# A change to a kernel

A Trainium2 kernel in raw Bass. Each change is traced through the code before it is run; then its result is given, and at the end why.

## The inputs

From the reference program:

~~~python
D_MODEL = 2048
BATCH = 1
SEQ = 256
DEPTH = 1
MIX_WIDTH = D_MODEL
ATTN_WIDTH = MIX_WIDTH // 2
N_ATTN_HEADS = 8
HEAD_DIM = ATTN_WIDTH // N_ATTN_HEADS
ROT_DIM = HEAD_DIM // 4
ROPE_THETA = 500000.0
MOBA_BLOCK = 256
MOBA_TOPK = 3
Q_CHUNK = 32
REC_WIDTH = MIX_WIDTH - ATTN_WIDTH
N_REC_BLOCKS = 16
REC_BLOCK_DIM = REC_WIDTH // N_REC_BLOCKS
CONV_WIDTH = 4
RGLRU_C = 8.0
IN_COLS = 3 * ATTN_WIDTH + 2 * REC_WIDTH
D_FF = ((8 * D_MODEL // 3 + 127) // 128) * 128
FFN_HALF = 0.5
EPS = 1e-6
kernel_name = "macaron_moba_rglru_hybrid_layer"
_drawn_inputs = setup_inputs
def setup_inputs(seed: int = 0) -> dict:
    key = jax.random.key(seed)
    ks = jax.random.split(key, 32)
    f32 = jnp.float32
    L = DEPTH
    def nrm(k, shape, scale):
        return jax.random.normal(k, shape, f32) * scale
    def gain(k, n):
        return 1.0 + 0.05 * jax.random.normal(k, (L, n), f32)
    a0 = jax.random.uniform(ks[13], (L, REC_WIDTH), f32, 0.9, 0.999)
    return {
        "x": nrm(ks[0], (BATCH, SEQ, D_MODEL), 1.0),
        "ffn1_pre_g": gain(ks[1], D_MODEL),
        "ffn1_w_gate_up": nrm(ks[2], (L, D_MODEL, 2 * D_FF), D_MODEL ** -0.5),
        "ffn1_w_down": nrm(ks[3], (L, D_FF, D_MODEL), D_FF ** -0.5),
        "ffn1_post_g": gain(ks[4], D_MODEL),
        "mix_pre_g": gain(ks[5], D_MODEL),
        "w_in": nrm(ks[6], (L, D_MODEL, IN_COLS), D_MODEL ** -0.5),
        "conv_w": nrm(ks[7], (L, CONV_WIDTH, REC_WIDTH), CONV_WIDTH ** -0.5),
        "conv_b": nrm(ks[8], (L, REC_WIDTH), 0.01),
        "rg_w_a": nrm(ks[9], (L, N_REC_BLOCKS, REC_BLOCK_DIM, REC_BLOCK_DIM), REC_BLOCK_DIM ** -0.5),
        "rg_b_a": nrm(ks[10], (L, REC_WIDTH), 0.01),
        "rg_w_x": nrm(ks[11], (L, N_REC_BLOCKS, REC_BLOCK_DIM, REC_BLOCK_DIM), REC_BLOCK_DIM ** -0.5),
        "rg_b_x": nrm(ks[12], (L, REC_WIDTH), 0.01),
        "rg_lambda": jnp.log(a0) - jnp.log1p(-a0),
        "attn_out_g": gain(ks[14], ATTN_WIDTH),
        "rec_out_g": gain(ks[15], REC_WIDTH),
        "w_out": nrm(ks[16], (L, MIX_WIDTH, D_MODEL), MIX_WIDTH ** -0.5),
        "mix_post_g": gain(ks[17], D_MODEL),
        "ffn2_pre_g": gain(ks[18], D_MODEL),
        "ffn2_w_gate_up": nrm(ks[19], (L, D_MODEL, 2 * D_FF), D_MODEL ** -0.5),
        "ffn2_w_down": nrm(ks[20], (L, D_FF, D_MODEL), D_FF ** -0.5),
        "ffn2_post_g": gain(ks[21], D_MODEL),
    }
def setup_inputs(seed=0):
    import zlib
    import numpy as np
    out = dict(_drawn_inputs(seed))
    spreads = {}
    factors = {'conv_b': 3.109, 'rg_b_a': 42.243, 'rg_b_x': 26.089, 'ffn2_post_g': 3.493}
    for name, (base, spread) in spreads.items():
        noise = np.random.default_rng([zlib.crc32(name.encode()), seed]).standard_normal(out[name].shape)
        drawn = base * np.exp(spread * noise) if base else spread * noise
        out[name] = __import__('jax').numpy.asarray(drawn.astype(out[name].dtype))
    for name, factor in factors.items():
        out[name] = (out[name] * factor).astype(out[name].dtype)
    return out
~~~

## The kernel

This version passes the check below. Parts that the changes do not touch are left out, as marked.

~~~python
from contextlib import ExitStack
import numpy as np
import concourse.bass as bass
from concourse import mybir
from concourse.alu_op_type import AluOpType as ALU
ACT = mybir.ActivationFunctionType
AX = mybir.AxisListType
F32 = mybir.dt.float32
F32R = mybir.dt.float32r
P = 128
T = 256
D = 2048
KD = D // P
FF = ((8 * D // 3 + 127) // 128) * 128
KF = FF // P
HEADS = 8
REC_TILES = 8
PIECE = 8
DOWN_PIECES = -(-KF // PIECE)
# ... lines 20 to 22 left out
OUT_BANKS = (3, 4, 0, 1)
# ... lines 24 to 26 left out
OUT = ATT + 6 * HEADS
UP2 = OUT + 2 * KD
DOWN2 = UP2 + 4 * KF
END = DOWN2 + DOWN_PIECES * KD
G_UP1, G_DOWN1 = 0, KF
# ... lines 32 to 38 stand in the diff
    0, 16, 32, 48, 56, 64, 80, 96)
C_CONV_W, C_CONV_B, C_BA, C_BX, C_LAM, C_EPS = 112, 144, 152, 160, 168, 176
N_PARAM = 178
def tiles(eng, count, peel, unroll, tail=0):
    for n in range(peel):
        yield n, n
    rounds = (count - peel - tail) // unroll
    if rounds:
        with eng.Fori(0, rounds) as i:
            for r in range(unroll):
                yield i * unroll + (peel + r), peel + r
    for n in range(peel + rounds * unroll, count):
        yield n, n
def layer(nc, x, up1, down1, rec_in, att_in, out_w, up2, down2, params, gates, rope, consts, y):
    with ExitStack() as ctx:
        def sem(name):
            return ctx.enter_context(nc.semaphore(name))
        top = [(nc.sbuf_base + 63) // 64 * 64]
        def place(name, shape, dtype=F32, at=None):
            size = -(-4 * int(np.prod(shape[1:])) // 32) * 32
            offset = top[0] if at is None else at[0]
            if at is None:
                top[0] += size
            else:
                at[0] += size
            return nc.alloc_sbuf_tensor_at(name, shape, dtype, offset=offset)
# ... lines 65 to 69 left out
        param = place("channel_params", [P, N_PARAM])
        ones = place("ones", [P, P])
        pre_scale = place("pre_scale", [P, T])
        post_scale = place("post_scale", [P, T])
# ... lines 74 to 77 left out
        hidden_base = top[0]
        hidden = place("hidden_hi_lo", [P, KF, 2 * T], F32R)
        hidden_end = top[0]
        assert hidden_end <= nc.sbuf_usable_end
        at = [f_base]
        gate_w = place("gate_weights", [P, REC_TILES, 2, P], at=at)
        mask = place("causal_mask", [P, 3 * P], at=at)
        ident = place("identity", [P, P], at=at)
        rope_t = place("rope_tables", [32, 2, T], at=at)
        rope_tmp = place("rope_tmp", [32, 2, T], at=at)
        v_rows = place("v_rows", [P, 2, P], at=at)
        assert at[0] <= hidden_base
# ... lines 90 to 116 stand in the diff
        x_loaded = [sem(f"x_loaded{i}") for i in range(4)]
        raw_loaded = [sem(f"raw_loaded{i}") for i in range(SLOTS)]
        hi_done, lo_done, piece_used = sem("hi_done"), sem("lo_done"), sem("piece_used")
        bank_read, evacuated, scaled = sem("bank_read"), sem("evacuated"), sem("scaled")
        fin_add = sem("fin_add")
        silu_done, gated, h_hi, h_lo = sem("silu_done"), sem("gated"), sem("h_hi"), sem("h_lo")
        sq_done, sq_summed = sem("sq_done"), sem("sq_summed")
        norm_summed, norm_root, norm_ready = sem("norm_summed"), sem("norm_root"), sem("norm_ready")
        f_scaled, x_new, op_hi, op_lo = sem("f_scaled"), sem("x_new"), sem("op_hi"), sem("op_lo")
        x_squared, tree = sem("x_squared"), sem("tree")
        y_stored = sem("y_stored")
        pads_zero, conv0, conv_step, conv_done = sem("pads_zero"), sem("conv0"), sem("conv_step"), sem("conv_done")
        gr_squared, gelu_step, gelu_th, gelu_done = sem("gr_squared"), sem("gelu_step"), sem("gelu_th"), sem("gelu_done")
        gelu_mul, rec_den = sem("gelu_mul"), sem("rec_den")
        gatew_now, gates_done, gate_tanh, rec_step = sem("gatew_now"), sem("gates_done"), sem("gate_tanh"), sem("rec_step")
# ... lines 132 to 146 stand in the diff
        sq = scratch[:, 5 * T:6 * T]
        t3 = scratch[:, 0:3 * T].rearrange("p (i t) -> p i t", i=3)
        prob = scratch[:, 3 * T:3 * T + 3 * P]
        prob_t = scratch[:, 3 * T + 3 * P:3 * T + 6 * P]
        def both(ap, n=2):
            return ap.unsqueeze(1).to_broadcast([ap.shape[0], n, T])
        def size_of(n_static):
            for first in (DOWN1, DOWN2):
                if first <= n_static < first + DOWN_PIECES * KD:
                    j = (n_static - first) % DOWN_PIECES
                    return P * (min(KF, PIECE * (j + 1)) - PIECE * j)
# ... lines 158 to 165 stand in the diff
            def load(n, s, src):
                if s >= SLOTS:
                    sp.wait_ge(lo_done, n - (SLOTS - 1))
                sp.dma_start(raw[:, s % SLOTS, 0:size_of(s)], src).then_inc(raw_loaded[s % SLOTS], 16)
            def load_quad(w, base, between=lambda j: None):
                for j in range(8):
                    kh, i = divmod(j, 4)
                    load(base + j, base + j, w[i, :, kh * PIECE * P:(kh + 1) * PIECE * P])
# ... lines 174 to 187 left out
            def load_groups(w, base, count, per, peel, unroll, after=lambda i: None):
                for g, s in tiles(sp, count, peel, unroll):
                    if peel and s < 2:
                        continue
                    for kh in range(2):
                        for i in range(per):
                            j = kh * per + i
                            src = w[bass.ds(g * per + i, 1), :, kh * PIECE * P:(kh + 1) * PIECE * P]
# ... lines 196 to 199 left out
            def load_down(w, base):
                for d, s in tiles(sp, KD, 0, 2):
                    for j in range(DOWN_PIECES):
                        a = base + s * DOWN_PIECES + j
                        src = w[bass.ds(d, 1), :, j * PIECE * P:j * PIECE * P + size_of(a)]
# ... lines 205 to 225 left out
        def _(pe):
            def piece(n, s, bank, k0, moving, first, last, k_ready=None, one_half=False):
                pe.wait_ge(lo_done, n + 1)
                for kk in range(size_of(s) // P):
                    k = k0 + kk
                    if k_ready is not None:
                        k_ready(k)
                    cols = slice(kk * P, (kk + 1) * P)
                    if one_half:
                        nc.tensor.matmul(banks[:, bank, 0:T], w_hi[:, s % SLOTS, cols], moving[:, k, 0:T],
                                         start=first and kk == 0, stop=False)
                        nc.tensor.matmul(banks[:, bank, 0:T], w_hi[:, s % SLOTS, cols], moving[:, k, T:2 * T],
                                         start=False, stop=False)
                    else:
                        nc.tensor.matmul(banks[:, bank, :], w_hi[:, s % SLOTS, cols], moving[:, k, :],
                                         start=first and kk == 0, stop=False)
                    mm = nc.tensor.matmul(banks[:, bank, 0:T], w_lo[:, s % SLOTS, cols], moving[:, k, 0:T],
                                          start=False, stop=last and kk == size_of(s) // P - 1)
                mm.then_inc(piece_used, 1)
            def quad(base, first_bank, n_op):
# ... lines 246 to 258 left out
                for j in range(2 if n_op else 0, 8):
                    kh, i = divmod(j, 4)
                    piece(base + j, base + j, (first_bank + i) % 4, kh * PIECE, operand, kh == 0, kh == 1,
                          (lambda k: pe.wait_ge(op_lo, n_op + k + 1)) if i == 0 else None)
            def group(g, s, base, bank):
                for j in range(4):
                    kh, i = divmod(j, 2)
# ... lines 266 to 269 left out
            def post_sums(phase, g_last):
                pe.wait_ge(sq_summed, (KD - 1) * (phase + 1))
                nc.tensor.matmul(banks[:, 5, 0:T], ones[:, :], post_scale[:, :], start=True, stop=False)
                pe.wait_ge(bank_read, g_last + 1)
                nc.tensor.matmul(banks[:, 5, 0:T], ones[:, :], sq, start=False, stop=True).then_inc(norm_summed, 1)
            def ffn(up_base, down_base, g_up, g_down, norms, n_op, n_h):
# ... lines 276 to 281 left out
                for d, s in tiles(pe, KD, 4, 4, tail=1):
# ... lines 283 to 288 left out
                    for j in range(DOWN_PIECES):
                        a = down_base + s * DOWN_PIECES + j
                        ready = (lambda k: pe.wait_ge(h_lo, n_h + k + 1)) if s == 0 else None
# ... lines 292 to 306 left out
            for g, s in tiles(pe, REC_TILES, 4, 2):
                if s >= 2:
                    pe.wait_ge(evacuated, g + (G_REC - 1))
                    group(g, s, REC, 2 * ((s + 1) % 2))
                    gate_products(g - 2, s - 2)
            def scores(h, s):
# ... lines 313 to 318 left out
                nc.tensor.matmul(banks[:, 6, 0:P], q[:, 0:P], k[:, 0:P], start=True, stop=True)
                nc.tensor.matmul(banks[:, 6, P:2 * P], q[:, P:T], k[:, P:T], start=True, stop=True)
                nc.tensor.matmul(banks[:, 6, 2 * P:3 * P], q[:, P:T], k[:, 0:P], start=True, stop=True)\
                    .then_inc(scored, 1)
            def turn_v(h, s):
# ... lines 324 to 330 stand in the diff
            def turn_probs(h):
                pe.wait_ge(p_ready, h * 2 + 2)
                nc.tensor.transpose(banks[:, 6, 0:P], prob[:, 0:P], ident[:, :])
                nc.tensor.transpose(banks[:, 6, P:2 * P], prob[:, 2 * P:3 * P], ident[:, :])
                nc.tensor.transpose(banks[:, 6, 2 * P:3 * P], prob[:, P:2 * P], ident[:, :]).then_inc(p_turned, 1)
            def weighted_v(h):
                pe.wait_ge(v_copied, h + 1)
                pe.wait_ge(p_copied, h + 1)
                nc.tensor.matmul(banks[:, 7, T:2 * T], v_rows[:, 0, :], prob_t[:, 0:T], start=True, stop=False)
                nc.tensor.matmul(banks[:, 7, T + P:2 * T], v_rows[:, 1, :], prob_t[:, T:T + P],
                                 start=False, stop=True).then_inc(pv_done, 1)
            for h, s in tiles(pe, HEADS, 4, 2, tail=2):
                b0 = 3 * ((s + 1) % 2)
                if s >= 1:
                    pe.wait_ge(evacuated, h + (G_ATT - 1))
                else:
                    pe.wait_ge(evacuated, G_ATT - 1)
                for j in range(6):
                    kh, i = divmod(j, 3)
                    piece(h * 6 + (ATT + j), ATT + s * 6 + j, b0 + i, kh * PIECE, operand, kh == 0, kh == 1)
# ... lines 351 to 354 left out
                    if s >= 2 and j == 2:
                        weighted_v(h - 2)
                    if s >= 1 and j == 3:
                        scores(h - 1, s - 1)
                        turn_v(h - 1, s - 1)
# ... lines 360 to 400 stand in the diff
            def split_hi(n, s):
                act.wait_ge(raw_loaded[s % SLOTS], n * 4 + (16 - 4 * (s % SLOTS)))
                if s >= SLOTS:
                    act.wait_ge(piece_used, n - (SLOTS - 1))
                cols = slice(0, size_of(s))
                nc.scalar.copy(w_hi[:, s % SLOTS, cols], raw[:, s % SLOTS, cols]).then_inc(hi_done, 1)
            def right(pieces, e, bank, n, dst):
                act.wait_ge(piece_used, pieces)
                act.wait_ge(evacuated, e)
                nc.scalar.copy(dst, banks[:, bank:bank + n, T:2 * T]).then_inc(bank_read, 1)
# ... lines 411 to 415 left out
            def hidden_hi(n, n_h):
                act.wait_ge(gated, n + (n_h + 1))
                nc.scalar.copy(hidden[:, bass.ds(n, 1), 0:T].rearrange("p a t -> p (a t)"), sg).then_inc(h_hi, 1)
            def root(m, dst, scale, eps_col):
                act.wait_ge(norm_summed, m + 1)
# ... lines 421 to 427 stand in the diff
                                     ACT.Square).then_inc(sq_done, 1)
            def operand_hi(gain, updated):
                for k in range(KD):
                    if updated is None:
                        if k % 4 == 0:
                            split_hi(k // 4, k // 4)
# ... lines 434 to 438 left out
                    nc.scalar.mul(operand[:, k, 0:T], xs[:, k, :], param[:, gain + k:gain + k + 1]).then_inc(op_hi, 1)
            def x_squares(half):
                for c in (2 * half, 2 * half + 1):
                    nc.scalar.activation(squares[:, 4 * c:4 * c + 4, :], xs[:, 4 * c:4 * c + 4, :],
                                         ACT.Square).then_inc(x_squared, 1)
            def warm_sqrt(n):
                nc.scalar.activation(warm[:, n:n + 1], param[:, C_EPS:C_EPS + 1], ACT.Sqrt)
            def square_last(pieces, e, bank, phase):
                act.wait_ge(piece_used, pieces)
                act.wait_ge(sq_summed, (KD - 1) * (phase + 1))
                nc.scalar.activation(sq, banks[:, bank, 0:T], ACT.Square).then_inc(bank_read, 1)
# ... lines 450 to 539 left out
            for n, s in tiles(act, REC_TILES, 4, 2):
# ... lines 541 to 552 left out
                if s >= 1:
                    right(REC + 6 if s == 1 else n * 4 + REC, n + (G_REC - 1), 2 * (s % 2), 2, t2)
            def softmax_exp(h):
                act.wait_ge(softmax_step, 4 * h + 4)
                scale = P ** -0.5
                nc.scalar.activation(prob[:, 0:P], prob[:, 0:P], ACT.Exp, bias=stat[:, 2:3], scale=scale,
                                     accum_out=stat[:, 4:5]).then_inc(exp_done, 1)
                nc.scalar.activation(prob[:, P:3 * P], prob[:, P:3 * P], ACT.Exp, bias=stat[:, 3:4], scale=scale,
                                     accum_out=stat[:, 5:6]).then_inc(exp_done, 1)
            def copy_v(h):
                act.wait_ge(v_turned, h + 1)
                if h >= 1:
                    act.wait_ge(pv_done, h)
                nc.scalar.copy(v_rows[:, :, :].rearrange("p a t -> p (a t)"), banks[:, 7, 0:T]).then_inc(v_copied, 1)
# ... lines 567 to 581 stand in the diff
                nc.scalar.activation(tanh_la[:, :, :], tanh_la[:, :, :], ACT.Sqrt).then_inc(root_t, 1)
            def rec_square(j):
                act.wait_ge(rec_done, j + 1)
# ... lines 585 to 628 stand in the diff
                    if h == 3 and j == 0:
# ... lines 630 to 675 stand in the diff
            after_down(None, G_DOWN2, 2, 7, 4.0 / D, 1)
        @block.vector
        def _(dve):
            v = nc.vector
            def split_lo(n, s):
                dve.wait_ge(hi_done, n + 1)
                cols = slice(0, size_of(s))
                v.tensor_tensor(w_lo[:, s % SLOTS, cols], raw[:, s % SLOTS, cols],
                                w_hi[:, s % SLOTS, cols].bitcast(F32), ALU.subtract).then_inc(lo_done, 1)
            def add_halves(e, bank, n, src, dst):
                dve.wait_ge(bank_read, e + 1)
                v.tensor_tensor(dst, banks[:, bank:bank + n, 0:T], src, ALU.add).then_inc(evacuated, 1)
            def scale_tokens(e, ap, n):
                dve.wait_ge(evacuated, e + 1)
                v.tensor_tensor(ap, ap, both(pre_scale[:, :], n), ALU.mult).then_inc(scaled, 1)
            def gate_hidden(n, n_h):
                dve.wait_ge(silu_done, n + (n_h + 1))
                v.tensor_tensor(sg, sg, gu[:, 1, :], ALU.mult).then_inc(gated, 1)
# ... lines 694 to 699 left out
            def inverse(m, ap):
                dve.wait_ge(norm_root, m + 1)
                v.reciprocal(ap, ap).then_inc(norm_ready, 1)
            def add_square(d, s, n_sq):
                dve.wait_ge(sq_done, d + (n_sq + 1))
                if s == 0:
                    v.tensor_copy(post_scale[:, :], sq).then_inc(sq_summed, 1)
                else:
                    dve.wait_ge(sq_summed, d + n_sq)
                    v.tensor_tensor(post_scale[:, :], post_scale[:, :], sq, ALU.add).then_inc(sq_summed, 1)
# ... lines 710 to 768 left out
            def copy_last(e, bank):
                dve.wait_ge(bank_read, e + 1)
                v.tensor_copy(f[:, KD - 1, :], banks[:, bank, 0:T]).then_inc(evacuated, 1)
# ... lines 772 to 867 left out
            def softmax_max(h):
                dve.wait_ge(scored, h + 1)
                if h >= 1:
                    dve.wait_ge(p_turned, h)
                v.tensor_tensor(prob, banks[:, 6, 0:3 * P], mask[:, :], ALU.add).then_inc(softmax_step, 1)
                dve.wait_ge(softmax_step, 4 * h + 1)
                v.tensor_reduce(stat[:, 0:1], prob[:, 0:P], AX.X, ALU.max).then_inc(softmax_step, 1)
                v.tensor_reduce(stat[:, 1:2], prob[:, P:3 * P], AX.X, ALU.max).then_inc(softmax_step, 1)
                dve.wait_ge(softmax_step, 4 * h + 3)
                v.tensor_scalar(stat[:, 2:4], stat[:, 0:2], -(P ** -0.5), None, ALU.mult).then_inc(softmax_step, 1)
            def softmax_divide(h):
                dve.wait_ge(exp_done, 2 * h + 2)
                v.reciprocal(stat[:, 6:8], stat[:, 4:6]).then_inc(rec_den, 1)
                dve.wait_ge(rec_den, h + 1)
                v.tensor_scalar(prob[:, 0:P], prob[:, 0:P], stat[:, 6:7], None, ALU.mult).then_inc(p_ready, 1)
                v.tensor_scalar(prob[:, P:3 * P], prob[:, P:3 * P], stat[:, 7:8], None, ALU.mult).then_inc(p_ready, 1)
            def scan(j):
                dve.wait_ge(u_done, j + 1)
                v.tensor_tensor_scan(decay[:, j, :], decay[:, j, :], gated_in[:, j, :], 0.0, ALU.mult, ALU.add)\
# ... lines 887 to 889 left out
                v.scalar_tensor_tensor(gated_in[:, j, :], decay[:, j, :], 0.5, gelu[:, j, :], ALU.mult, ALU.mult)\
                    .then_inc(rec_done, 1)
            def att_evacuate(h):
                if h >= 1:
                    dve.wait_ge(v_turned, h)
                    dve.wait_ge(scored, h)
# ... lines 896 to 930 stand in the diff
                for j in range(6 if h < HEADS else 4):
# ... lines 932 to 1003 stand in the diff
            update_x(7, 2 * KD, C_FFN2_POST, None, None)
        @block.gpsimd
        def _(pool):
            p = nc.gpsimd
            def add_f(n):
                for k in range(KD):
# ... lines 1010 to 1012 left out
                    p.tensor_tensor(xs[:, k, :], xs[:, k, :], f[:, k, :], ALU.add).then_inc(x_new, 1)
            def tree_sum(n):
                spans = [(4, 4), (8, 4), (12, 4), (2, 2), (1, 1)]
                for step, (start, width) in enumerate(spans):
# ... lines 1017 to 1019 left out
                    p.tensor_tensor(squares[:, 0:width, :], squares[:, 0:width, :],
                                    squares[:, start:start + width, :], ALU.add).then_inc(tree, 1)
# ... lines 1022 to 1027 left out
            for n in range(REC_TILES):
# ... lines 1029 to 1040 left out
                p.tensor_tensor(gelu[:, n, :], gelu[:, n, :], gr, ALU.add).then_inc(gelu_done, 1)
            pool.wait_ge(root_t, 1)
            pool.wait_ge(rec_step, 5 * REC_TILES)
            def u(j):
                p.tensor_tensor(gated_in[:, j, :], gated_in[:, j, :], tanh_la[:, j, :], ALU.mult).then_inc(u_done, 1)
            def add_rec_square(j):
                pool.wait_ge(rec_sqd, j + 1)
                if j == 0:
                    p.tensor_copy(post_scale[:, :], rec_sq[:, :]).then_inc(rec_sum, 1)
                else:
                    pool.wait_ge(rec_sum, j)
                    p.tensor_tensor(post_scale[:, :], post_scale[:, :], rec_sq[:, :], ALU.add).then_inc(rec_sum, 1)
            def add_att_square(h):
                pool.wait_ge(att_sqd, h + 1)
                if h == 0:
                    p.tensor_copy(att_total[:, :], gelu_tmp[:, :]).then_inc(att_sum, 1)
                elif h < HEADS - 1:
                    pool.wait_ge(att_sum, h)
                    p.tensor_tensor(att_total[:, :], att_total[:, :], gelu_tmp[:, :], ALU.add).then_inc(att_sum, 1)
                else:
# ... lines 1061 to 1076 stand in the diff
def weight_tiles(w, order):
    k, n = w.shape
    tiled = w.reshape(k // P, P, n // P, P).transpose(2, 1, 0, 3)
    return np.ascontiguousarray(tiled[order]).reshape(n // P, P, k)
# ... lines 1081 to 1129 left out
~~~

## The check

Each version is built for the chip and then run in the instruction-level simulator with its race detector on. The run must end, and the outputs must be finite and agree with the reference within bounds. A version can fail by a data race, a semaphore race, a deadlock, NaN or inf, wrong values, a read of memory that it has not written, or a refusal by the build. The simulator fills memory that was never written with NaN and refuses most reads of bytes that still belong to an earlier tile.

## Change 1, to the kernel above

~~~diff
--- before.py
+++ after.py
@@ -32,7 +32,7 @@
 G_REC = G_DOWN1 + KD
 G_ATT = G_REC + REC_TILES
 G_OUT = G_ATT + HEADS
-G_UP2 = G_OUT + KD
+G_UP2 = G_OUT + 2 * KD
 G_DOWN2 = G_UP2 + KF
 assert all(n % SLOTS == 0 for n in (DOWN1, REC, ATT, OUT, UP2, DOWN2, END))
 C_FFN1_PRE, C_FFN1_POST, C_MIX_PRE, C_REC_OUT, C_ATT_OUT, C_MIX_POST, C_FFN2_PRE, C_FFN2_POST = (
@@ -90,27 +90,25 @@
         at = [hidden_base]
         merged = place("merged_hi_lo", [P, KD, 2 * T], F32R, at=at)
         squares = place("squares", [P, KD, T], at=[hidden_base])
-        att_plain = place("attention_hi_lo", [P, HEADS, 2 * T], F32R, at=[at[0]])
         decay = place("decay", [P, REC_TILES, T], at=at)
         tanh_la = place("tanh_half_log_a", [P, REC_TILES, T], at=at)
         gated_in = place("gated_in", [P, REC_TILES, T], at=at)
-        rec_half = place("output_rec_half", [P, 4, 2 * T], at=[at[0]])
         gelu = place("gelu", [P, REC_TILES, T], at=at)
         att = place("attention_out", [P, HEADS, T], at=at)
         xg = place("xr_and_gr", [P, 2, T + 4], at=at)
+        half_norms = place("half_norms", [P, 2, T], at=[at[0]])
         conv = place("conv_out", [P, 2, T], at=at)
         gelu_tmp = place("gelu_tmp", [P, T], at=at)
         gate_t = place("gate_tanh", [P, 2, T], at=at)
+        att_total = place("attention_squares", [P, T], at=[at[0]])
         q_rec = place("q_rec", [P, T], at=at)
         gate_w2 = place("gate_weights_now", [P, 2, 2, P], at=at)
         rec_sq = place("rec_square", [P, T], at=at)
         rec_const = place("rec_const", [P, 4, REC_TILES], at=at)
         soft = place("softplus_tmp", [P, 8, REC_TILES], at=at)
         stat = place("softmax_stats", [P, 8], at=at)
-        assert at[0] <= hidden_end, (at[0], hidden_end)
-        at = [hidden_base + 4 * KD * T]
         qkv = place("q_k_v", [P, 3, T], at=at)
-        att_total = place("attention_squares", [P, T], at=at)
+        assert at[0] <= nc.sbuf_usable_end
         banks = ctx.enter_context(nc.psum_tensor("banks", [P, 8, 512], F32))
         params_loaded, ones_set = sem("params_loaded"), sem("ones_set")
         gates_loaded, mixer_loaded = sem("gates_loaded"), sem("mixer_loaded")
@@ -132,15 +130,13 @@
         soft_step, soft_act = sem("soft_step"), sem("soft_act")
         root_t, u_done, scan_step, rec_done = sem("root_t"), sem("u_done"), sem("scan_step"), sem("rec_done")
         rec_sqd, rec_sum = sem("rec_sqd"), sem("rec_sum")
-        m_f, m_hi, m_lo = sem("m_f"), sem("m_hi"), sem("m_lo")
+        rec_made, rec_lo, att_made, att_lo = sem("rec_made"), sem("rec_lo"), sem("att_made"), sem("att_lo")
         rope_step, scored, softmax_step, exp_done = (
             sem("rope_step"), sem("scored"), sem("softmax_step"), sem("exp_done"))
         v_turned, v_copied, p_ready, p_turned, p_copied = (
             sem("v_turned"), sem("v_copied"), sem("p_ready"), sem("p_turned"), sem("p_copied"))
-        plain_hi, plain_lo = sem("plain_hi"), sem("plain_lo")
-        half_read, half_summed, half_scaled, half_added = (
-            sem("half_read"), sem("half_summed"), sem("half_scaled"), sem("half_added"))
-        pv_done, att_copied, att_sqd, att_sum = sem("pv_done"), sem("att_copied"), sem("att_sqd"), sem("att_sum")
+        rec_scaled, att_scaled, halves_added = sem("rec_scaled"), sem("att_scaled"), sem("halves_added")
+        pv_done, att_sqd, att_sum = sem("pv_done"), sem("att_sqd"), sem("att_sum")
         t2 = scratch[:, 0:2 * T].rearrange("p (i t) -> p i t", i=2)
         gu = scratch[:, 2 * T:4 * T].rearrange("p (i t) -> p i t", i=2)
         sg = scratch[:, 4 * T:5 * T]
@@ -158,8 +154,6 @@
             return P * PIECE
         def by_vector(k):
             return k % 3 == 2
-        def merged_now(j):
-            return ((8,), (9,), (10,), (11,), (12, 13), (14, 15), (), ())[j]
         block = ctx.enter_context(nc.Block())
         @block.sync
         def _(sp):
@@ -324,7 +318,7 @@
                 pe.wait_ge(rope_step, h * 4 + 4)
                 if s >= 1:
                     pe.wait_ge(v_copied, h)
-                    pe.wait_ge(att_copied, h)
+                    pe.wait_ge(att_made, h * 2)
                 pe.wait_ge(mixer_loaded, 3 * 16)
                 nc.tensor.transpose(banks[:, 7, 0:P], qkv[:, 2, 0:P], ident[:, :])
                 nc.tensor.transpose(banks[:, 7, P:2 * P], qkv[:, 2, P:T], ident[:, :]).then_inc(v_turned, 1)
@@ -360,41 +354,39 @@
                     if s == HEADS - 1 and j == 1:
                         pe.wait_ge(evacuated, G_ATT + HEADS - 1)
                         token_sums(post_scale[:, :], rec_sum, REC_TILES)
-            def out_piece(g, s, j):
+            def out_piece(g, s, j, ready=None):
+                if s >= 1 or j >= 4:
+                    pe.wait_ge(evacuated, g * 8 + (G_OUT - 3 + j))
                 kh, i = divmod(j, 4)
-                if kh == 0 and s >= 1:
-                    pe.wait_ge(evacuated, g * 4 + (G_OUT - 3 + i))
-                ready = (lambda k: pe.wait_ge(m_lo, k + 1)) if s == 1 and j == 4 else None
-                piece(g * 8 + (OUT + j), OUT + s * 8 + j, OUT_BANKS[i], kh * PIECE, merged, kh == 0, kh == 1,
-                      ready, one_half=s == KD // 4 - 1 and i == 3)
-            def rec_piece(i):
-                ready = (lambda k: pe.wait_ge(m_lo, k + 1)) if i == 0 else None
-                piece(OUT + i, OUT + i, OUT_BANKS[i], 0, merged, True, True, ready)
-            def att_piece(i):
-                pe.wait_ge(half_read, i + 1)
-                ready = (lambda k: pe.wait_ge(plain_lo, k + 1)) if i == 0 else None
-                piece(OUT + 4 + i, OUT + 4 + i, OUT_BANKS[i], 0, att_plain, True, True, ready)
+                piece(g * 8 + (OUT + j), OUT + s * 8 + j, OUT_BANKS[i], kh * PIECE, merged, True, True,
+                      ready, one_half=s == KD // 4 - 1 and j == 7)
             last = HEADS - 1
-            rec_piece(0)
+            def att_ready(k):
+                if k == PIECE + 2:
+                    weighted_v(last)
+                pe.wait_ge(att_lo, k - PIECE + 1)
+            pe.wait_ge(rec_lo, REC_TILES)
+            out_piece(0, 0, 0)
             turn_probs(last - 1)
-            rec_piece(1)
+            out_piece(0, 0, 1)
             scores(last, last)
             weighted_v(last - 1)
             pe.wait_ge(evacuated, G_ATT + HEADS)
-            rec_piece(2)
+            out_piece(0, 0, 2)
             turn_v(last, last)
+            out_piece(0, 0, 3)
             turn_probs(last)
-            rec_piece(3)
-            weighted_v(last)
-            att_piece(0)
+            out_piece(0, 0, 4, att_ready)
+            out_piece(0, 0, 5)
+            pe.wait_ge(norm_root, 4)
             token_sums(pre_scale[:, :], att_sum, HEADS)
-            for i in range(1, 4):
-                att_piece(i)
-            for g, s in tiles(pe, KD // 4, 2, 1, tail=1):
+            out_piece(0, 0, 6)
+            out_piece(0, 0, 7)
+            for g, s in tiles(pe, KD // 4, 1, 1, tail=1):
                 if s >= 1:
                     for j in range(8):
                         out_piece(g, s, j)
-            post_sums(1, G_OUT + KD - 1)
+            post_sums(1, G_OUT + 2 * KD - 1)
             ffn(UP2, DOWN2, G_UP2, G_DOWN2, 2, 2 * KD, KF)
         @block.scalar
         def _(act):
@@ -421,7 +413,8 @@
                 nc.scalar.activation(dst, banks[:, 5, 0:T], ACT.Sqrt, bias=param[:, C_EPS + eps_col:C_EPS + eps_col + 1],
                                      scale=scale).then_inc(norm_root, 1)
             def square_f(d, s, e, n_sq):
-                act.wait_ge(evacuated, e + 1)
+                if e is not None:
+                    act.wait_ge(evacuated, e + 1)
                 if s >= 1 or n_sq:
                     act.wait_ge(sq_summed, d + n_sq)
                 nc.scalar.activation(sq, f[:, bass.ds(d, 1), :].rearrange("p a t -> p (a t)"),
@@ -567,15 +560,21 @@
             def copy_probs(h):
                 act.wait_ge(p_turned, h + 1)
                 nc.scalar.copy(prob_t, banks[:, 6, 0:3 * P]).then_inc(p_copied, 1)
-            def copy_att(h):
+            def operand_halves(source, h, gain, k, gained, made):
+                scale = param[:, gain + h:gain + h + 1]
+                nc.scalar.mul(merged[:, k, 0:T], source, scale).then_inc(made, 1)
+                nc.scalar.mul(gained[:, h, :], source, scale).then_inc(made, 1)
+            def take_att(h):
                 act.wait_ge(pv_done, h + 1)
-                nc.scalar.copy(att[:, h, :], banks[:, 7, T:2 * T]).then_inc(att_copied, 1)
-                act.wait_ge(att_copied, h + 1)
                 if h >= 1:
                     act.wait_ge(att_sum, h)
                 else:
                     act.wait_ge(gelu_done, REC_TILES)
-                nc.scalar.activation(squares_att, att[:, h, :], ACT.Square).then_inc(att_sqd, 1)
+                if h < HEADS - 1:
+                    nc.scalar.activation(squares_att, banks[:, 7, T:2 * T], ACT.Square).then_inc(att_sqd, 1)
+                operand_halves(banks[:, 7, T:2 * T], h, C_ATT_OUT, PIECE + h, att, att_made)
+                if h == HEADS - 1:
+                    nc.scalar.activation(squares_att, banks[:, 7, T:2 * T], ACT.Square).then_inc(att_sqd, 1)
             squares_att = gelu_tmp[:, :]
             def root_tanh():
                 act.wait_ge(gate_tanh, 3 * REC_TILES)
@@ -585,44 +584,27 @@
                 if j >= 1:
                     act.wait_ge(rec_sum, j)
                 nc.scalar.activation(rec_sq[:, :], gated_in[:, j, :], ACT.Square).then_inc(rec_sqd, 1)
-            def merged_hi(k):
-                act.wait_ge(m_f, k + 1)
-                nc.scalar.copy(merged[:, k, 0:T], (gated_in if k < PIECE else att)[:, k % PIECE, :]).then_inc(m_hi, 1)
-            def att_hi(h):
-                act.wait_ge(att_copied, h + 1)
-                act.wait_ge(rec_done, REC_TILES)
-                nc.scalar.mul(att_plain[:, h, 0:T], att[:, h, :], param[:, C_ATT_OUT + h:C_ATT_OUT + h + 1])\
-                    .then_inc(plain_hi, 1)
-            def copy_rec_half(i):
-                act.wait_ge(piece_used, OUT + i + 1)
-                nc.scalar.copy(rec_half[:, i, :], banks[:, OUT_BANKS[i], :]).then_inc(half_read, 1)
+                operand_halves(gated_in[:, j, :], j, C_REC_OUT, j, gelu, rec_made)
             for h in range(HEADS + 1):
                 base = ATT + 6 * h
                 for j in range(6 if h < HEADS else 4):
+                    if h == HEADS and j == 3:
+                        right(base, G_ATT + h - 1, 3 * (h % 2), 3, t3)
                     split_hi(base + j, base + j)
                     if h >= 3 and j == 0:
-                        copy_att(h - 3)
-                    if h == HEADS - 1 and j in (1, 4):
-                        att_hi(2 * (j == 4))
-                        att_hi(2 * (j == 4) + 1)
-                    if h == HEADS and j == 2:
-                        att_hi(4)
-                        att_hi(5)
-                    if h == HEADS and j < 2:
-                        for k in range(4 * j, 4 * j + 4):
-                            merged_hi(k)
+                        take_att(h - 3)
                     if h < 2 and j < 2:
                         rec_stages(REC_TILES + h, REC_TILES + h, j)
                     if h < 2 and j == 5:
                         gate_tanhs(REC_TILES - 2 + h, REC_TILES - 2 + h)
                     if h >= 2 and j == 1:
                         copy_v(h - 2)
-                    if h >= 2 and j == 2:
+                    if h >= 2 and j == (2 if h < HEADS else 1):
                         softmax_exp(h - 2)
                     if j == 3 and h == 0:
                         right(ATT, G_ATT - 1, 2 * (REC_TILES % 2), 2, t2)
                         rec_stages(REC_TILES, REC_TILES, 3)
-                    if j == 3 and h >= 1:
+                    if j == 3 and 1 <= h < HEADS:
                         right(base, G_ATT + h - 1, 3 * (h % 2), 3, t3)
                     if j == 4 and h >= 2:
                         copy_probs(h - 2)
@@ -630,46 +612,42 @@
                         root_tanh()
                     if 3 <= h <= 6 and j in (3, 5):
                         rec_square(2 * (h - 3) + (j == 5))
-                    if h == HEADS - 1 and j == 4:
-                        root(3, post_scale[:, :], 1.0 / (REC_TILES * P), 0)
+            def out_right(n, s):
+                right(n + (OUT + 1), n + G_OUT, OUT_BANKS[s % 4], 1, t2[:, 0:1, :])
             copy_probs(HEADS - 2)
             split_hi(OUT + 4, OUT + 4)
-            copy_rec_half(0)
-            copy_att(HEADS - 2)
-            att_hi(HEADS - 2)
-            copy_rec_half(1)
+            out_right(0, 0)
+            take_att(HEADS - 2)
             softmax_exp(HEADS - 1)
+            out_right(1, 1)
             split_hi(OUT + 5, OUT + 5)
             copy_v(HEADS - 1)
+            out_right(2, 2)
+            split_hi(OUT + 6, OUT + 6)
+            warm_sqrt(0)
+            root(3, half_norms[:, 0, :], 1.0 / (REC_TILES * P), 0)
             copy_probs(HEADS - 1)
-            warm_sqrt(0)
-            split_hi(OUT + 6, OUT + 6)
-            copy_rec_half(2)
-            copy_att(HEADS - 1)
-            att_hi(HEADS - 1)
+            take_att(HEADS - 1)
+            out_right(3, 3)
             split_hi(OUT + 7, OUT + 7)
-            copy_rec_half(3)
-            root(4, pre_scale[:, :], 1.0 / (HEADS * P), 0)
             for g, s in tiles(act, KD // 4 - 1, 1, 1):
                 for j in range(8):
+                    out_right(g * 8 + (4 + j), 4 + j)
                     split_hi(g * 8 + (OUT + 8 + j), OUT + 8 + s * 8 + j)
+                    if s == 0 and j == 1:
+                        root(4, half_norms[:, 1, :], 1.0 / (HEADS * P), 0)
                     if j < 4:
-                        right(g * 8 + (OUT + 5 + j), g * 4 + (G_OUT + j), OUT_BANKS[j], 1, t2[:, 0:1, :])
-                        if s == 0:
-                            act.wait_ge(half_added, j + 1)
-                        square_f(g * 4 + j, s * 4 + j, g * 4 + (G_OUT + j), KD - 1)
-                    for k in merged_now(j) if s == 0 else ():
-                        merged_hi(k)
+                        act.wait_ge(halves_added, g * 4 + (j + 1))
+                        square_f(g * 4 + j, s * 4 + j, None, KD - 1)
             warm_sqrt(5)
-            for j in range(4):
-                if j < 3:
-                    split_hi(UP2 + j, UP2 + j)
-                e = G_OUT + KD - 4 + j
-                if j < 3:
-                    right(UP2 - 3 + j, e, OUT_BANKS[j], 1, t2[:, 0:1, :])
-                    square_f(KD - 4 + j, KD - 4 + j, e, KD - 1)
-                else:
-                    square_last(UP2, e, OUT_BANKS[j], 1)
+            for j in range(3):
+                out_right(2 * KD - 4 + j, j)
+                split_hi(UP2 + j, UP2 + j)
+                act.wait_ge(halves_added, KD - 3 + j)
+                square_f(KD - 4 + j, KD - 4 + j, None, KD - 1)
+            act.wait_ge(halves_added, KD)
+            act.wait_ge(sq_summed, 2 * (KD - 1))
+            nc.scalar.activation(sq, f[:, KD - 1, :], ACT.Square).then_inc(bank_read, 1)
             root(5, post_scale[:, :], 1.0 / D, 0)
             split_hi(UP2 + 3, UP2 + 3)
             ffn(UP2, DOWN2, G_UP2, G_DOWN2, 6, C_FFN2_PRE, KD, KF, 2 * KD - 2)
@@ -896,35 +874,19 @@
                 add_halves(G_ATT + h, 3 * ((h + 1) % 2), 3, t3, qkv[:, :, :])
                 scale_tokens(G_ATT + h, qkv[:, :, :], 3)
                 rotate(h)
-            def merge(k, m):
-                src = (gated_in if k < PIECE else att)[:, k % PIECE, :]
-                norm = post_scale if k < PIECE else pre_scale
-                v.scalar_tensor_tensor(src, src, param[:, C_REC_OUT + k:C_REC_OUT + k + 1], norm[:, :],
-                                       ALU.mult, ALU.mult).then_inc(m_f, 1)
-            def merged_lo(k):
-                dve.wait_ge(m_hi, k + 1)
-                src = (gated_in if k < PIECE else att)[:, k % PIECE, :]
-                v.tensor_tensor(merged[:, k, T:2 * T], src, merged[:, k, 0:T].bitcast(F32), ALU.subtract)\
-                    .then_inc(m_lo, 1)
-            def att_lo(h):
-                dve.wait_ge(plain_hi, h + 1)
-                if h == 0:
-                    dve.wait_ge(rec_done, REC_TILES)
-                v.scalar_tensor_tensor(att_plain[:, h, T:2 * T], att[:, h, :],
-                                       param[:, C_ATT_OUT + h:C_ATT_OUT + h + 1],
-                                       att_plain[:, h, 0:T].bitcast(F32), ALU.mult, ALU.subtract).then_inc(plain_lo, 1)
-            def sum_rec_half(i):
-                dve.wait_ge(half_read, i + 1)
-                v.tensor_tensor(f[:, i, :], rec_half[:, i, 0:T], rec_half[:, i, T:2 * T], ALU.add)\
-                    .then_inc(half_summed, 1)
-            def add_att_half(i):
-                if i >= 1:
-                    dve.wait_ge(half_added, i)
-                add_halves(G_OUT + i, OUT_BANKS[i], 1, t2[:, 0:1, :], t2[:, 1:2, :])
-                dve.wait_ge(evacuated, G_OUT + i + 1)
-                v.tensor_tensor(t2[:, 1, :], t2[:, 1, :], pre_scale[:, :], ALU.mult).then_inc(half_scaled, 1)
-                dve.wait_ge(half_scaled, i + 1)
-                v.tensor_tensor(f[:, i, :], f[:, i, :], t2[:, 1, :], ALU.add).then_inc(half_added, 1)
+            def out_rec(g, j):
+                add_halves(g * 8 + (G_OUT + j), OUT_BANKS[j], 1, t2[:, 0:1, :], f[:, bass.ds(g * 4 + j, 1), :])
+            def out_att(g, s, j):
+                if s >= 1 or j >= 1:
+                    dve.wait_ge(halves_added, g * 4 + j)
+                add_halves(g * 8 + (G_OUT + 4 + j), OUT_BANKS[j], 1, t2[:, 0:1, :], t2[:, 1:2, :])
+                dve.wait_ge(evacuated, g * 8 + (G_OUT + 5 + j))
+                v.tensor_tensor(t2[:, 1, :], t2[:, 1, :], half_norms[:, 1, :], ALU.mult).then_inc(att_scaled, 1)
+            def add_out(g, j):
+                dve.wait_ge(rec_scaled, g * 4 + (j + 1))
+                dve.wait_ge(att_scaled, g * 4 + (j + 1))
+                tile = f[:, bass.ds(g * 4 + j, 1), :]
+                v.tensor_tensor(tile, tile, t2[:, 1:2, :], ALU.add).then_inc(halves_added, 1)
             dve.wait_ge(mixer_loaded, 3 * 16)
             for h in range(HEADS + 1):
                 base = ATT + 6 * h
@@ -932,72 +894,62 @@
                     if h < 2 and j == 0:
                         rec_evacuate(REC_TILES - 2 + h, REC_TILES - 2 + h)
                     if h == HEADS and j == 3:
-                        softmax_divide(h - 2)
-                    if h == HEADS - 1 and j == 5:
-                        inverse(3, post_scale[:, :])
+                        att_evacuate(h - 1)
                     split_lo(base + j, base + j)
-                    if h == HEADS - 1 and j in (2, 4):
-                        att_lo(j - 2)
-                        att_lo(j - 1)
                     if h < 2 and j == 0 or h == 0 and j == 3:
                         rec_stages(REC_TILES + h, REC_TILES + h, j)
                     if h < 2 and j == 5:
                         recurrence_inputs(REC_TILES - 2 + h, REC_TILES - 2 + h)
-                    if h == HEADS and j < 2:
-                        for k in range(4 * j, 4 * j + 4):
-                            merged_lo(k)
-                    if h >= 2 and j == 1:
+                    if h >= 2 and j == (1 if h < HEADS else 0):
                         softmax_max(h - 2)
+                    if h == HEADS and j == 2:
+                        softmax_divide(h - 2)
                     if 2 <= h < HEADS and j == 3:
                         softmax_divide(h - 2)
-                    if h >= 1 and j == 3:
+                    if 1 <= h < HEADS and j == 3:
                         att_evacuate(h - 1)
                     if 3 <= h <= 6 and j in (2, 4):
                         scan(2 * (h - 3) + (j == 4))
-                    if h == HEADS - 1 and j == 5:
-                        dve.wait_ge(norm_ready, 4)
-                        for k in range(PIECE):
-                            merge(k, 3)
-                    if h == HEADS and j == 3:
-                        att_lo(4)
-                        att_lo(5)
+            softmax_max(HEADS - 1)
             split_lo(OUT + 4, OUT + 4)
-            sum_rec_half(0)
-            softmax_max(HEADS - 1)
-            att_lo(HEADS - 2)
-            sum_rec_half(1)
+            out_rec(0, 0)
             softmax_divide(HEADS - 1)
+            out_rec(0, 1)
             split_lo(OUT + 5, OUT + 5)
+            out_rec(0, 2)
             split_lo(OUT + 6, OUT + 6)
-            sum_rec_half(2)
-            att_lo(HEADS - 1)
+            inverse(3, half_norms[:, 0, :])
+            out_rec(0, 3)
             split_lo(OUT + 7, OUT + 7)
-            sum_rec_half(3)
-            inverse(4, pre_scale[:, :])
-            dve.wait_ge(norm_ready, 5)
             for g, s in tiles(dve, KD // 4 - 1, 1, 1):
-                for j in range(8):
-                    split_lo(g * 8 + (OUT + 8 + j), OUT + 8 + s * 8 + j)
-                    if s == 0 and j < 4:
-                        add_att_half(j)
-                        add_square(j, j, KD - 1)
-                    elif j < 4:
-                        add_halves(g * 4 + (G_OUT + j), OUT_BANKS[j], 1, t2[:, 0:1, :], f[:, bass.ds(g * 4 + j, 1), :])
-                        add_square(g * 4 + j, s * 4 + j, KD - 1)
-                    if s == 0:
-                        if j == 0:
-                            dve.wait_ge(plain_lo, HEADS)
-                        for k in merged_now(j):
-                            merge(k, 4)
-                        for k in merged_now(j):
-                            merged_lo(k)
+                for j in range(4):
+                    if s == 0 and j == 0:
+                        split_lo(OUT + 8, OUT + 8)
+                        split_lo(OUT + 9, OUT + 9)
+                        inverse(4, half_norms[:, 1, :])
+                        dve.wait_ge(norm_ready, 5)
+                    out_att(g, s, j)
+                    if s or j >= 2:
+                        split_lo(g * 8 + (OUT + 8 + j), OUT + 8 + s * 8 + j)
+                    add_out(g, j)
+                    add_square(g * 4 + j, s * 4 + j, KD - 1)
+                for j in range(4):
+                    out_rec(g + 1, j)
+                    split_lo(g * 8 + (OUT + 12 + j), OUT + 12 + s * 8 + j)
+            g = KD // 4 - 1
             for j in range(3):
+                out_att(g, g, j)
                 split_lo(UP2 + j, UP2 + j)
-                k = KD - 4 + j
-                add_halves(G_OUT + k, OUT_BANKS[j], 1, t2[:, 0:1, :], f[:, k:k + 1, :])
-                add_square(k, k, KD - 1)
+                add_out(g, j)
+                add_square(KD - 4 + j, KD - 4 + j, KD - 1)
+            dve.wait_ge(piece_used, UP2)
+            dve.wait_ge(halves_added, KD - 1)
+            v.tensor_tensor(t2[:, 1, :], banks[:, OUT_BANKS[3], 0:T], half_norms[:, 1, :], ALU.mult)\
+                .then_inc(evacuated, 1)
+            dve.wait_ge(evacuated, G_OUT + 2 * KD)
+            dve.wait_ge(rec_scaled, KD)
+            v.tensor_tensor(f[:, KD - 1, :], f[:, KD - 1, :], t2[:, 1, :], ALU.add).then_inc(halves_added, 1)
             inverse(5, post_scale[:, :])
-            copy_last(G_OUT + KD - 1, OUT_BANKS[3])
             update_x(5, KD, C_MIX_POST, C_FFN2_PRE, 2 * KD, UP2)
             ffn(UP2, DOWN2, G_UP2, G_DOWN2, 6, KF, 2 * KD - 2)
             after_down(None, G_DOWN2, 7)
@@ -1061,16 +1013,29 @@
                     pool.wait_ge(att_sum, h)
                     pool.wait_ge(scaled, KF + REC_TILES + HEADS)
                     p.tensor_tensor(pre_scale[:, :], att_total[:, :], gelu_tmp[:, :], ALU.add).then_inc(att_sum, 1)
+            def operand_rest(h, k, gained, made, lo):
+                pool.wait_ge(made, 2 * h + 2)
+                p.tensor_tensor(merged[:, k, T:2 * T], gained[:, h, :], merged[:, k, 0:T].bitcast(F32),
+                                ALU.subtract).then_inc(lo, 1)
             for j in range(2):
                 u(j)
             for h in range(3, 7):
                 add_att_square(h - 3)
+                operand_rest(h - 3, PIECE + h - 3, att, att_made, att_lo)
                 for j in (2 * (h - 3), 2 * (h - 3) + 1):
                     if j + 2 < REC_TILES:
                         u(j + 2)
                     add_rec_square(j)
+                    operand_rest(j, j, gelu, rec_made, rec_lo)
             for h in range(4, HEADS):
-                add_att_square(h)
+                if h < HEADS - 1:
+                    add_att_square(h)
+                operand_rest(h, PIECE + h, att, att_made, att_lo)
+            add_att_square(HEADS - 1)
+            pool.wait_ge(norm_ready, 4)
+            for k in range(KD):
+                pool.wait_ge(evacuated, G_OUT + 8 * (k // 4) + k % 4 + 1)
+                p.tensor_tensor(f[:, k, :], f[:, k, :], half_norms[:, 0, :], ALU.mult).then_inc(rec_scaled, 1)
             add_f(1)
             tree_sum(2)
             add_f(2)
~~~

### Trace

**Step 1. The diff, hunk by hunk.**
- Constants: `G_UP2 = G_OUT + 2 * KD`, so the output phase now makes 32 bank evacuations.
- Places: `att_plain` and `rec_half` go. `half_norms` takes `conv`'s bytes, `att_total` takes `q_rec`'s, and `qkv` moves past `stat`. The bound becomes `nc.sbuf_usable_end`.
- Semaphores: `m_*`, `plain_*`, `half_*` and `att_copied` go. `rec_made`, `rec_lo`, `att_made`, `att_lo`, `rec_scaled`, `att_scaled` and `halves_added` come.
- `merged_now` is removed.
- PE: `turn_v` waits on `att_made`. `out_piece` runs every piece as its own group in banks 3, 4, 0, 1. `weighted_v(last)` sits inside piece 4.
- ACT: `square_f` takes `e=None`. `take_att`, `operand_halves` and `out_right` are new, and the head loop, the tail and the output loop are reordered.
- DVE: `out_rec`, `out_att` and `add_out` are new. The head loop's softmax and evacuation places move, and the output loop is rewritten.
- Pool: `operand_rest` makes the low halves, and a 16-step loop scales `f` by `half_norms[:, 0]`.

**Step 2. Space.** The mixer's buffers sum to 32768 (`merged`) + 5 × 8192 + 2080 + 2048 + 1024 + 2048 + 1024 + 2048 + 1024 + 128 + 256 + 32 + 3072 = 88512 bytes. `hidden` has 43 × 512 × 4 = 88064. The end lies 448 bytes past `hidden_end`. Several placements before it are left out, so the total cannot be formed. Growth is small and the printed assert would stop an overrun. No fault is shown.

**Step 3. Aliases.** Does `half_norms` hit live `conv` data? Its first write is `root(3, ...)`, after `norm_summed` 4, which needs `rec_sum` 8, which needs the scans, which need `pool.wait_ge(rec_step, 5 * REC_TILES)`. The recurrence inputs precede that. `att_total` is first written by Pool behind the same wait. `gelu[:, j]` is overwritten in `rec_square(j)` after `act.wait_ge(rec_done, j + 1)`, and the instruction that sets `rec_done` is its last reader. These close as far as the printed lines go.

**Step 4. Heads, middle trip.** For h = 4, ACT's `take_att(1)` needs `pv_done` 2 and `att_sum` 1. Pool gives `att_sum` 1 in its h = 3 round, then `operand_rest(0, ...)` needs `att_made` 2, already reached. `turn_v(2)` waits for `att_made` 4, and both `take_att(1)` reads of bank 7 that feed the products come before that count. The square is issued ahead of them on the strict FIFO ACT queue. This matches the old cadence.

**Step 5. Tail up to the fourth output piece.** With h = 8, DVE does `split_lo(OUT)`, `softmax_max(6)`, `split_lo(OUT+1)`, `split_lo(OUT+2)`, `softmax_divide(6)`, `att_evacuate(7)`, `split_lo(OUT+3)`. ACT supplies `softmax_exp(6)` at j = 1 and `right` at j = 3 ahead of `split_hi(OUT+3)`. Piece 0 needs `rec_lo` 8 and `lo_done` OUT+1, both met. `turn_probs(6)` gets `p_ready` 14. Evacuation of head 7 brings `evacuated` to G_ATT+8 = G_OUT, freeing banks 0 and 1 for pieces 2 and 3.

ACT's `out_right(0, 0)` waits for `piece_used` OUT+1 and `evacuated` G_OUT. `out_rec(0, 0)` makes G_OUT+1. `out_right(1)`, `(2)` and `(3)` wait for G_OUT+1, +2 and +3, supplied by `out_rec(0, 0)`, `(0, 1)` and `(0, 2)`. After `out_rec(0, 3)` the count is G_OUT+4.

**Step 6. Piece 4.** `att_ready` calls `weighted_v(7)` at k = 10. `v_copied` 8 and `p_copied` 8 have their producers earlier on ACT. `take_att(7)` then gets `pv_done` 8 and `att_sum` 7, `operand_rest(7, ...)` gives `att_lo` 8, and piece 4 ends with `piece_used` OUT+5. Bank 7 is apart from bank 3, so the open group in bank 3 is not disturbed.

**Step 7. First trip of the output loops, ACT.** `tiles(act, 3, 1, 1)` yields g = 0, s = 0. In order:
- j = 0: `out_right(4, 4)` waits for `piece_used` OUT+5 and `evacuated` G_OUT+4, both met. `split_hi(OUT + 8, ...)` then makes `hi_done` OUT+9.
- `halves_added` 1: `act.wait_ge(halves_added, g * 4 + (j + 1))` stands inside j = 0, before j = 1 is reached at all. It needs `add_out(0, 0)` on DVE.
- j = 1: `out_right(5, 5)` waits for `evacuated` G_OUT+5, and only after it come `split_hi(OUT + 9, ...)` and `root(4, half_norms[:, 1, :], ...)`.

**Step 8. The same trip on DVE.** The queue after `split_lo(OUT + 7, ...)` is:
- `split_lo(OUT + 8, OUT + 8)`, waiting for `hi_done` OUT+9: met.
- `split_lo(OUT + 9, OUT + 9)`, whose `dve.wait_ge(hi_done, n + 1)` wants OUT+10.
- `inverse(4, ...)`, wanting `norm_root` 5.
- `out_att(0, 0, 0)`, which would make `evacuated` G_OUT+5.
- `add_out(0, 0)`, which would make `halves_added` 1.

Can `hi_done` OUT+10 arrive earlier by another route? Each `split_hi` adds one, and pieces up to OUT+8 give OUT+9. The tenth comes from `split_hi(OUT + 9)`, behind ACT's wait for `halves_added` 1. That count has only `add_out` and the final DVE add as producers. ACT therefore waits for DVE's `add_out(0, 0)`, and DVE waits for ACT's `split_hi(OUT + 9)`. Even without the `halves_added` wait, `out_right(5, 5)` would close a second cycle through `evacuated` G_OUT+5. `inverse(4)` closes a third through `root(4)`.

**Step 9. Is the evacuation base right?** `right(base, G_ATT + h - 1, ...)` reads head h−1 after exactly G_ATT+h−1 evacuations, and `out_piece` waits for G_OUT+1 before reusing bank 3. Both agree with a start of G_OUT. PE, Pool and SP add to neither `hi_done` nor `halves_added` in printed lines.

**Step 10. Remaining places.** For s = 1, j = 0, PE waits for g·8+G_OUT−3, the evacuation of bank 3 by `out_att(g-1, ..., 0)`: correct. The last counts are 31 `out_right` calls plus the final Square, giving `bank_read` G_OUT+32, which `post_sums` wants. Pool's `f` loop waits on `evacuated` G_OUT+8·(k//4)+k%4+1, the right `out_rec`. Operands are legal: Pool's new instructions touch SBUF only, and the final DVE multiply has one PSUM input.

**Step 11. Weighing.** The arithmetic of banks and counts holds, and no earlier race shows in the printed lines. The circular wait in the first trip of the output loops is met on every schedule, because both queues issue in order. The forecast is a hang with ACT stopped at `halves_added` 1 and DVE stopped at `hi_done` OUT+10.

Verdict before the run: it deadlocks (chance of passing: 4 in 100).

### Result

The version deadlocked.

~~~text
DeadlockException: Deadlock detected!
simulate(): machine quiescent with 19 timeline(s) still parked — deadlock:
  core 0 I-10943: parked on SemWait { wait: SyncWait { sync_type: semaphore, id: 116, ant_name: Some("evacuated"), wait_mode: sem_ge_imm, wait_value: Some(84), wait_reg: None }, receive_overhead_ns: 35 }
  core 0 I-11104: parked on SemWait { wait: SyncWait { sync_type: semaphore, id: 113, ant_name: Some("lo_done"), wait_mode: sem_ge_reg, wait_value: None, wait_reg: Some("SP_tmp_618") }, receive_overhead_ns: 0 }
  core 0 I-4249: parked on SemWait { wait: SyncWait { sync_type: semaphore, id: 116, ant_name: Some("evacuated"), wait_mode: sem_ge_reg, wait_value: None, wait_reg: Some("PE_tmp_4245") }, receive_overhead_ns: 12 }
[cut]
~~~

## Trying a fix

Step 8 found this cycle. `evacuated` 84 is G_OUT + 9 (75 + 9), Pool's scaling of `f[:, 4]`; the message's ACT and DVE waits are cut. The repair puts `root(4)` before ACT's `halves_added` wait and `split_lo(OUT + 9)` after `add_out(0, 0)`.

~~~diff
--- before.py
+++ after.py
@@ -635,5 +635,5 @@
                     out_right(g * 8 + (4 + j), 4 + j)
                     split_hi(g * 8 + (OUT + 8 + j), OUT + 8 + s * 8 + j)
-                    if s == 0 and j == 1:
+                    if s == 0 and j == 0:
                         root(4, half_norms[:, 1, :], 1.0 / (HEADS * P), 0)
                     if j < 4:
@@ -926,9 +926,8 @@
                     if s == 0 and j == 0:
                         split_lo(OUT + 8, OUT + 8)
-                        split_lo(OUT + 9, OUT + 9)
                         inverse(4, half_norms[:, 1, :])
                         dve.wait_ge(norm_ready, 5)
                     out_att(g, s, j)
-                    if s or j >= 2:
+                    if s or j >= 1:
                         split_lo(g * 8 + (OUT + 8 + j), OUT + 8 + s * 8 + j)
                     add_out(g, j)
~~~

ACT now issues `split_hi(OUT + 8)` and `root(4)` before waiting for `halves_added` 1, so DVE can reach `add_out(0, 0)`. Then `out_right(5, 5)` and `split_hi(OUT + 9)` follow, and `split_lo(OUT + 9)` stands where later tiles have theirs. The sums behind `root(4)` need only piece 5 and `att_sum` 8. All counts keep their totals. The remaining risk is a race over reused bytes that the hang hid, in lines left out. Chance of passing: 80 in 100.

The patched version passed the check.

The run confirms the reordered first trip: the patched version ends with values within bounds, though it was not run on a chip, and neither moved line was tested alone. The patch cures the fault and gives up the early split of OUT + 9 ahead of `out_att(0, 0, 0)`. The forecast's "need only piece 5 and `att_sum` 8" is false: `pe.wait_ge(norm_root, 4)` also precedes `token_sums`.

## Why change 1 failed

The rule comes from the code: two in-order queues must not each wait for an instruction behind the other's wait. Before the change, `root(4)` and `inverse(4)` stood ahead of the output loops, and each trip's `split_lo` came before that tile's add, as ACT's `split_hi` did before its `half_added` wait. A chip would hang too (not run), since the Trainium skill, in Debugging Trainium Hangs, names unsatisfiable semaphore waits as a cause.

The trace in hindsight. The trace's forecast was right. Steps 7 and 8 decided it by setting ACT's order beside DVE's, and they also found the cycles through `root(4)` and `out_right(5, 5)`. The patched version has none of the three. Recounted: 88512 and 88064 bytes, 31 `out_right` calls and `bank_read` G_OUT+32 hold. Step 2's doubt about space rested on left-out placements; the version was built, so the bound held. The message does not print the two stops named in step 11.

To carry over. When a loop on one engine gains a wait for another engine's result, or a line moves across such a wait or its producer, write both queues side by side, the first trip and a later one, and check that nothing ahead of the producer waits for work behind that wait, peeled prefetches and one-off roots included.
